# A change to a kernel

A Trainium2 kernel in raw Bass. Each change is traced through the code before it is run; then its result is given, and at the end why.

## The inputs

From the reference program:

~~~python
D_MODEL = 1024
BATCH = 1
SEQ = 256
DEPTH = 1
HEAD_DIM = 64
DIL_GROUPS = ((128, 1), (512, 4), (2048, 16))
N_DIL_GROUPS = 3
A_HEADS_PER_GROUP = 4
A_HEADS = N_DIL_GROUPS * A_HEADS_PER_GROUP
A_WIDTH = A_HEADS * HEAD_DIM
A_OUT = A_HEADS_PER_GROUP * HEAD_DIM
SB_HEADS = 8
SB_WIDTH = SB_HEADS * HEAD_DIM
BLOCK = 128
ROPE_THETA = 10000.0
MEM_LEN = 256
X_HEADS = 4
X_HEAD_DIM = 128
X_WIDTH = X_HEADS * X_HEAD_DIM
D_FF = ((8 * D_MODEL // 3 + 127) // 128) * 128
CONV_WIDTH = 3
EPS = 1e-6
IN_COLS = 3 * A_WIDTH + 3 * SB_WIDTH + 2 * D_MODEL
DEPTH_2 = 2
CHUNK = 64
D_POOL = D_MODEL // 4
POOL_WINDOWS = (2, 4, 8, 16)
N_POOL_GROUPS = len(POOL_WINDOWS)
POOL_GROUP = D_POOL // N_POOL_GROUPS
D_GMLP = 3 * D_MODEL // 8
GMLP_HEADS = 4
GMLP_HEAD_DIM = D_GMLP // GMLP_HEADS
GMLP_BLOCK = 128
D_CONV = D_MODEL - D_POOL - D_GMLP
CONV_WIDTH_2 = 31
D_MIX = D_POOL + D_GMLP + D_CONV
D_IN = D_POOL + 2 * D_GMLP + 2 * D_CONV
D_FF_2 = 2816
N_EXPERTS = 8
TOP_K = 2
def setup_inputs(seed=0):
    out = dict(first_inputs(seed))
    for name, value in second_inputs(seed + 1).items():
        if name != "x":
            out[name + "_2"] = value
    return out
def setup_inputs(seed=0):
    import zlib
    import numpy as np
    out = dict(_drawn_inputs(seed))
    spreads = {}
    factors = {'b_gate': 8.0,
     'ln_x_g': 4.219,
     'ln_mem_g': 7.967,
     'ln_ffn_g': 6.452,
     'conv_b': 8.0,
     'gm_norm_g_2': 3.542,
     'conv_ln_b_2': 3.648,
     'conv_pw_b_2': 2.989}
    for name, (base, spread) in spreads.items():
        noise = np.random.default_rng([zlib.crc32(name.encode()), seed]).standard_normal(out[name].shape)
        drawn = base * np.exp(spread * noise) if base else spread * noise
        out[name] = __import__('jax').numpy.asarray(drawn.astype(out[name].dtype))
    for name, factor in factors.items():
        out[name] = (out[name] * factor).astype(out[name].dtype)
    return out
~~~

## The kernel

This version passes the check below. Parts that the changes do not touch are left out, as marked.

~~~python
from contextlib import ExitStack
import numpy as np
import concourse.bass as bass
from concourse import mybir
F = mybir.dt.float32
FR = mybir.dt.float32r
I32 = mybir.dt.int32
ALU = mybir.AluOpType
ACT = mybir.ActivationFunctionType
AX = mybir.AxisListType.X
CAP = 128
NEG = -1.0e30
# ... lines 13 to 60 left out
        for to in range(256):
# ... lines 62 to 85 left out
    def op(self, fn, *waits, inc=True):
        self.wait(*waits)
        if inc:
            self.n += 1
            self.items.append(lambda e: fn(e).then_inc(self.sem, 1))
        else:
            self.items.append(fn)
        return (self.sem, self.n)
# ... lines 94 to 111 left out
class Banks:
    def __init__(self, banks):
        self.aps, self.free, self.order, self.at = banks, [[] for _ in banks], list(range(len(banks))), 0
    def use(self, order):
        self.order, self.at = list(order), 0
# ... lines 117 to 120 left out
def program(nc, x, mem, consts, w, out, cap):
    ctx = ExitStack()
    with ctx:
        def sem(name):
            return ctx.enter_context(nc.semaphore(name))
        def at(name, shape, off, dt=F):
            n = int(np.prod(shape[1:])) * 4
            assert off + n <= nc.sbuf_usable_end, (name, off, n)
            return nc.alloc_sbuf_tensor_at(name, shape, dt, offset=off)
        arena = nc.sbuf_bytes_remaining() if callable(nc.sbuf_bytes_remaining) else nc.sbuf_bytes_remaining
        base = nc.sbuf_usable_end - arena
        base += -base % 32
        KB = 1024
        splitH = [at(f"splitH{i}", [128, 2048], base + 16 * KB * i, FR) for i in range(3)]
        splitL = [at(f"splitL{i}", [128, 2048], base + 16 * KB * i + 8 * KB, FR) for i in range(3)]
        b0 = base + 48 * KB
        raw = [at(f"raw{i}", [128, 2048], b0 + 8 * KB * i) for i in range(5)]
        splitH.append(at("splitH3", [128, 2048], b0 + 24 * KB, FR))
# ... lines 139 to 146 stand in the diff
        cb = at("cb", [128, 256], b0)
        prm = at("prm", [128, 512], b0 + KB)
        sm = at("sm", [128, 256], b0 + 3 * KB)
        ph = b0 + 4 * KB
        ident, ones = cb[:, 0:128], cb[:, 128:256]
        banks = [ctx.enter_context(nc.psum_tensor(f"bank{i}", [128, 512], F)) for i in range(8)]
        ps = Banks(banks)
        pe, act, dve, pool, sp = (Queue(sem(n)) for n in ("s_pe", "s_act", "s_dve", "s_pool", "s_sp"))
        engines = [pe, act, dve, pool]
        def fence():
            toks = [q.now() for q in engines]
            for q in engines:
                q.wait(*[t for t in toks if t[1]])
            return [t for t in toks if t[1]]
        small = [Count(sem(f"s_small{i}")) for i in range(60)]
# ... lines 162 to 246 left out
        class Weights:
            def __init__(self, between):
# ... lines 249 to 254 left out
                self.ready = {}
# ... lines 256 to 296 left out
            def split_half(self, q):
# ... lines 298 to 300 left out
                a = act.op(lambda e: e.activation(h[:, o], r[:, o], ACT.Copy), landed)
                d = dve.op(lambda e: e.tensor_tensor(l[:, o], r[:, o], h[:, o].bitcast(F), ALU.subtract), a, landed)
                self.halves[q] = [a, d]
                if q == 1:
                    self.user[0] = 0
                    self.ready[0] = self.halves[0] + self.halves[1]
                    self.slots[s] = (r, self.slots[s][1], self.ready[0])
# ... lines 308 to 312 left out
            def begin_split(self):
# ... lines 314 to 324 left out
                a = act.op(lambda e: e.activation(h[:, 0:size], r[:, 0:size], ACT.Copy), self.landed[n], over)
                def residual():
# ... lines 327 to 329 left out
                    self.ready[n] = [a, d]
# ... lines 331 to 338 left out
            def take(self, key, depth=None):
# ... lines 340 to 349 left out
                return v[0], v[1], self.ready[n], n
# ... lines 351 to 362 left out
            return e.matmul(o, ll, rh, start=False, stop=stop)
        def chunks_of(product, kcs, by, ready, *waits):
            if by is None or not pe.news([by[b] for _, b in kcs]):
                def f(e):
                    for q, (a, b) in enumerate(kcs):
                        last = product(e, q, a, b)
                    return last
                return pe.op(f, ready, *waits)
            for q, (a, b) in enumerate(kcs):
                t = pe.op(lambda e, q=q, a=a, b=b: product(e, q, a, b), ready, by[b], *waits)
            return t
        def wstat(W_, o, nH, nL, m, kcs, start, stop, *waits, by=None):
            H, L, ready, _ = W_
            def product(e, q, a, b):
# ... lines 377 to 382 stand in the diff
                return mm3(e, o, nH[:, b, tb * 128:(tb + 1) * 128], nL[:, b, tb * 128:(tb + 1) * 128],
                           H[:, a, cols[0]:cols[1]], L[:, a, cols[0]:cols[1]],
                           start and q == 0, stop and q == len(kcs) - 1)
            return chunks_of(product, kcs, by, ready, *waits)
        def k8(t):
            return t[:, :].rearrange("p (c n) -> p c n", c=8)
        nAH, nAL, nBH, nBL = k8(RAH), k8(RAL), k8(RBH), k8(RBL)
        def split_from_psum(h, l, src, *waits, scale=None):
            a = act.op(lambda e: e.activation(h, src, ACT.Copy) if scale is None else
                       e.activation(h, src, ACT.Identity, scale=scale), *waits)
            if scale is None:
                d = dve.op(lambda e: e.tensor_tensor(l, src, h.bitcast(F), ALU.subtract), a, *waits)
            else:
                d = dve.op(lambda e: e.scalar_tensor_tensor(l, src, scale, h.bitcast(F), ALU.mult,
# ... lines 397 to 405 left out
        def newton(cols, t):
# ... lines 407 to 412 left out
            for _ in range(3):
# ... lines 414 to 440 left out
        def unit_rows(src, scr, r, tr):
            got = {}
            for q, c0, c1 in ((dve, 0, 256), (act, 640, 1024), (dve, 256, 640)):
                ts = []
                for tb in range(2):
# ... lines 446 to 448 left out
                    else:
                        ts.append(act.op(lambda e, tb=tb, c0=c0, c1=c1: e.activation(
                            scr[:, tb, c0:c1], src[:, tb, c0:c1], ACT.Copy, scale=r[:, tb:tb + 1]), tr[tb]))
# ... lines 452 to 454 left out
        def norm_cols(scr, ts, gname, g0, H, L, *waits, ks=range(8)):
            got = []
            for k in ks:
                b = ps.take()
                def f(e, b=b, k=k):
                    for tb in range(2):
                        last = e.transpose(banks[b][:, tb * 128:tb * 128 + 128],
                                           scr[:, tb, k * 128:(k + 1) * 128], ident)
                    return last
                t = pe.op(f, ts[k], ps.free[b])
                g = split_from_psum(H[:, k, :], L[:, k, :], banks[b][:, 0:256], t, *waits,
# ... lines 466 to 469 left out
        def norm_T(src, scr, gname, g0, H, L, slot, *waits):
            ts = norm_rows(src, scr, slot, *waits)
            got = norm_cols(scr, ts, gname, g0, H, L, *waits)
# ... lines 473 to 482 left out
        def param_loads(which, row, eng):
            loads = []
            for name, k in which:
# ... lines 486 to 498 left out
        def cload(t, first, last, eng=None):
# ... lines 500 to 528 left out
        def over_columns(R, D, td, *waits):
            b = ps.take()
            def f(e):
                for tb in range(2):
                    last = e.matmul(banks[b][:, 128 * tb:128 * tb + 128], ones, D[:, tb, :], start=True, stop=True)
                return last
            t = pe.op(f, td, lc, ps.free[b])
            tR = act.op(lambda e: e.activation(R[:, :], banks[b][:, 0:256], ACT.Copy), t, *waits)
# ... lines 537 to 540 left out
            def f(e):
                for tb in range(2):
                    last = e.transpose(banks[b][:, tb * 128:tb * 128 + 128], src[:, tb, k * 128:(k + 1) * 128], ident)
                return last
            return b, pe.op(f, ps.free[b], lc, *waits)
        def split_rows(bt, gname, H, L, k):
            b, t = bt
            g = split_from_psum(H[:, k, :], L[:, k, :], banks[b][:, 0:256], t, tprm, scale=pcol(gname, k))
# ... lines 549 to 561 left out
        tprm.append(act.op(lambda e, b=b: e.activation(prm[:, 0:16], banks[b][:, 0:16], ACT.Copy), t))
        ps.free[b] = list(tprm)
        turned += [turn_rows(X, k, lx) for k in range(2, 7)]
        nx = [split_rows(turned[k], "ln_mix_g", nAH, nAL, k) for k in range(4)]
        turned.append(turn_rows(X, 7, lx))
        W.split_half(0)
        nx += [split_rows(turned[k], "ln_mix_g", nAH, nAL, k) for k in range(4, 8)]
# ... lines 569 to 573 left out
        def other_params():
            b = ps.take()
            def f(e):
                for i in range(4):
                    last = e.transpose(banks[b][:, i * 128:(i + 1) * 128], stage[:, i, :], ident)
                return last
            t = pe.op(f, rest, ps.free[b])
            tp = act.op(lambda e: e.activation(prm[:, 16:512], banks[b][:, 16:512], ACT.Copy), t)
# ... lines 582 to 592 left out
        yTH = at("yTH", [128, 6, 256], ph + 60 * KB, FR)
        yTL = at("yTL", [128, 6, 256], ph + 66 * KB, FR)
        all8 = [(k, k) for k in range(8)]
        def evac(dst, src, *waits, eng=act):
            if eng is act:
                return act.op(lambda e: e.activation(dst, src, ACT.Copy), *waits)
# ... lines 599 to 615 left out
        Wt = W.take("qk", 1)
# ... lines 617 to 619 left out
        for ks in (all8[:4], all8[4:]):
            pair_t = [wstat(first, banks[pair[m]][:, 0:256], nAH, nAL, m, ks, ks[0][0] == 0, ks[0][0] == 4,
                            ps.free[pair[m]], by=parts) for m in range(2)]
# ... lines 623 to 635 left out
        for unit in range(2, 12):
# ... lines 637 to 639 left out
            t = wstat(Wt, banks[b][:, 0:256], nAH, nAL, unit % 2, all8, True, True, ps.free[b], by=nx)
# ... lines 641 to 668 left out
        def put(dstf, toks, r, tr):
            def g(tb, src, t):
                toks.append(act.op(lambda e: e.activation(dstf(tb), src, ACT.Copy, scale=r[:, tb:tb + 1]), t, tr[tb]))
# ... lines 672 to 674 left out
        for s, _ in enumerate(v_proj("va", 512, put(lambda tb: vA[:, tb, 0:512], va_t, rx, trx), nAH, nAL, nx)):
# ... lines 676 to 685 left out
        Wt = W.take("va2")
        for tb in range(2):
            b = ps.take()
            t = tstat(Wt, banks[b][:, 0:256], nAH, nAL, tb, all8, (0, 256), True, True, ps.free[b])
            va_t.append(act.op(lambda e, b=b, tb=tb: e.activation(
                vA[:, tb, 512:768], banks[b][:, 0:256], ACT.Copy, scale=rx[:, tb:tb + 1]), t, trx[tb]))
# ... lines 692 to 697 left out
        def fill_b():
            for s in range(4):
                Wt = W.take("qkb")
                for m in range(2):
                    u = 2 * s + m
                    b = ps.take()
                    t = wstat(Wt, banks[b][:, 0:256], nAH, nAL, m, all8, True, True, ps.free[b])
# ... lines 705 to 710 left out
            yield from v_proj("vb", 512, put(lambda tb: vB[:, tb, :], vb_t, rx, trx), nAH, nAL, nx)
# ... lines 712 to 726 left out
        def attn_a():
# ... lines 728 to 730 left out
            for i in range(len(its) + 2):
                if i < len(its):
                    j, tb = its[i]
                    W_ = 128 * (tb + 1)
# ... lines 735 to 739 left out
                    def f(e, W_=W_, heads=heads, place=place, tb=tb):
                        for g, h in heads:
                            b, c = place(g)
                            p0 = (h % 2) * 64
                            last = e.matmul(banks[b][:, c:c + W_], qA[p0:p0 + 64, h // 2, tb * 128:tb * 128 + 128],
                                            kA[p0:p0 + 64, h // 2, 0:W_], start=True, stop=True)
                        return last
                    need = [qk_ready[h // 2] for _, h in heads] + [qk_ready[6 + h // 2] for _, h in heads]
# ... lines 748 to 764 left out
                    n = 3 * W_
# ... lines 766 to 770 left out
                if 1 <= i <= len(its):
# ... lines 772 to 776 left out
                    def f(e, S=S, nblk=nblk, bk=bk):
                        for x_ in range(nblk):
                            last = e.transpose(banks[bk[x_ // 4]][:, (x_ % 4) * 128:(x_ % 4) * 128 + 128],
                                               S[:, x_ * 128:(x_ + 1) * 128], ident)
                        return last
                    t = pe.op(f, st[q], [ps.free[b] for b in bk])
                    free[q % 2] = [t]
                    ev = []
                    for y_, b in enumerate(bk):
                        n = min(4, nblk - 4 * y_) * 128
                        ev.append(evac(Pt[:, 512 * y_:512 * y_ + n], banks[b][:, 0:n], t, st.get(("v", q - 2))))
                        ps.free[b] = [ev[-1]]
                    st[("t", q)] = ev
# ... lines 790 to 794 left out
                    def f(e, Pt=Pt, j=j, tb=tb, b=b):
                        blocks = [(g, sb) for g in range(3) for sb in range(tb + 1)]
                        for x_, (g, sb) in enumerate(blocks):
                            h = 4 * g + j
                            last = e.matmul(banks[b][(j % 2) * 64:(j % 2) * 64 + 64, tb * 128:tb * 128 + 128],
                                            vA[:, sb, h * 64:(h + 1) * 64], Pt[:, x_ * 128:(x_ + 1) * 128],
                                            start=(x_ == 0), stop=(x_ == len(blocks) - 1))
                        return last
# ... lines 803 to 811 left out
        def weave(main, filler, n=1):
            at_ = 0
            for _ in main:
# ... lines 815 to 818 left out
            for _ in filler:
# ... lines 820 to 833 left out
                        def f(e, b=b, p0=p0, i=i):
                            e.matmul(banks[b][:, 0:256], kB[p0:p0 + 64, i, 0:128], qB[p0:p0 + 64, i, :],
                                     start=True, stop=True)
                            return e.matmul(banks[b][:, 256:384], kB[p0:p0 + 64, i, 128:256],
                                            qB[p0:p0 + 64, i, 128:256], start=True, stop=True)
# ... lines 839 to 855 left out
                        def f(e, b=b, l=l, n=n):
                            e.matmul(banks[b][:, 0:384], suf, l[:, n:n + 384], start=True, stop=False)
                            return e.matmul(banks[b][:, 128:256], ones, l[:, n + 256:n + 384], start=False,
                                            stop=True)
# ... lines 860 to 871 left out
                    def f(e, aT=aT, b=b, q=q):
                        for p0, n, h in ((0, 0, 2 * q), (64, 384, 2 * q + 1)):
                            e.matmul(banks[b][p0:p0 + 64, 0:256], vB[:, 0, h * 64:(h + 1) * 64],
                                     aT[:, n:n + 256], start=True, stop=False)
                            last = e.matmul(banks[b][p0:p0 + 64, 128:256], vB[:, 1, h * 64:(h + 1) * 64],
                                            aT[:, n + 256:n + 384], start=False, stop=True)
                        return last
# ... lines 879 to 891 left out
        def fill_gates():
            for s in range(4):
                for q, key in enumerate(("ga", "gb")):
                    Wt = W.take(key, 2)
                    for m in range(2):
                        u = 2 * s + m
                        b = ps.take()
                        t = wstat(Wt, banks[b][:, 0:256], nAH, nAL, m, all8, True, True, ps.free[b])
# ... lines 900 to 917 left out
        Wt = W.take("bra")
# ... lines 919 to 925 left out
        for s in range(4):
# ... lines 927 to 948 left out
            ta = act.op(lambda e, h=h, v=v: e.activation(h, v, ACT.Copy), tm_, mixf)
# ... lines 950 to 954 left out
        def down(Wt, nH, nL, kcs, start, stop, *waits, by=None, acc=(0, 1, 2, 3)):
            got = []
            for i, b in enumerate(acc):
                half = i % 2
                got.append(tstat(Wt, banks[b][:, :], nH, nL, i // 2, kcs, (512 * half, 512 * half + 512),
                                 start, stop, ps.free[b] if start else None, *waits, by=by))
# ... lines 961 to 993 left out
        class Lazy:
            def __init__(self, gcol, H, L, rows, home, table):
                self.gcol, self.H, self.L, self.rows, self.table = gcol, H, L, rows, table
# ... lines 997 to 1003 left out
                def f(e):
                    for tb in range(2):
                        last = e.transpose(banks[b][:, tb * 128:tb * 128 + 128],
                                           X[:, tb, k * 128:(k + 1) * 128], ident)
                    return last
                self.tp = pe.op(f, self.tx[0][k // 4], self.tx[1][k // 4], ps.free[b])
                return self.tp
            def split(self, k, b, t):
                self.n[k] = split_from_psum(self.H[:, k, :], self.L[:, k, :], banks[b][:, 0:256], t,
                                            scale=self.gcol(k))
                ps.free[b] = self.n[k]
            def last_slab(self, Wt, nH, nL, kcs, *waits, by=None, acc=(0, 1, 2, 3), spare=(4, 5, 6, 7)):
                self.tx = ([None, None], [None, None])
                self.acc, self.spare = acc, spare
                def bank(i):
                    h = i % 2
                    return tstat(Wt, banks[acc[i]][:, :], nH, nL, i // 2, kcs, (512 * h, 512 * h + 512),
                                 False, True, *waits, by=by)
# ... lines 1022 to 1053 left out
            def first_pair(self, Wt, bk):
                nH, nL = self.H, self.L
                for m in range(2):
                    wstat(Wt, banks[bk[m]][:, 0:256], nH, nL, m, all8[:4], True, False, ps.free[bk[m]], by=self.n)
                self.later()
                tt = [wstat(Wt, banks[bk[m]][:, 0:256], nH, nL, m, all8[4:], False, True, by=self.n)
                      for m in range(2)]
                W.release(Wt[3], tt[1])
                return tt
            def spread(self):
                R, D, td = self.R, self.D, self.td
                b = ps.take()
                def f(e):
                    for tb in range(2):
                        last = e.matmul(banks[b][:, 128 * tb:128 * tb + 128], ones, D[:, tb, :],
                                        start=True, stop=True)
                    return last
                t = pe.op(f, td, ps.free[b])
                self.tR = act.op(lambda e: e.activation(R[:, :], banks[b][:, 0:256], ACT.Copy), t)
                ps.free[b] = [self.tR]
            def second_pair(self, Wt, bk, between=None):
                tt = [wstat(Wt, banks[bk[0]][:, 0:256], self.H, self.L, 0, all8, True, True, ps.free[bk[0]], by=self.n)]
# ... lines 1076 to 1078 left out
                tt.append(wstat(Wt, banks[bk[1]][:, 0:256], self.H, self.L, 1, all8, True, True, ps.free[bk[1]],
                                by=self.n))
                W.release(Wt[3], tt[1])
                return tt
            def scaled(self, dst, src, *waits):
                return dve.op(lambda e: e.tensor_tensor(dst, src, self.R[:, :], ALU.mult), self.tR, *waits)
# ... lines 1085 to 1087 left out
        lz = Lazy(gain("ln_x_g", 0), nAH, nAL, Rows(0), ph + 50 * KB, ACT.Exp)
        for s in range(4):
            Wt = W.take("wo", 2 if s == 3 else 3)
            kcs = [(0, 2 * s), (1, 2 * s + 1)]
            if s < 3:
                t = down(Wt, mixH, mixL, kcs, s == 0, False, by=n1, acc=acc_wo)
                W.release(Wt[3], t[3])
            else:
                lz.last_slab(Wt, mixH, mixL, kcs, by=n1, acc=acc_wo, spare=(0, 1, 2, 3))
        ps.use([4, 5, 6, 7, 0, 1, 2, 3])
        q_t = {}
        tt = []
        bk = [ps.take() for _ in range(4)]
        tt += lz.first_pair(W.take("xq", 1), bk[0:2])
        tt += lz.second_pair(W.take("xq", 1), bk[2:4])
        for u in range(4):
            q_t[u] = lz.scaled(qB[:, u, :], banks[bk[u]][:, 0:256], tt[u])
# ... lines 1105 to 1113 left out
                def f(e, b=b, i=i):
                    for tb in range(2):
                        last = e.matmul(banks[b][:, 256 * tb:256 * tb + 256], qB[:, i, tb * 128:tb * 128 + 128],
                                        kX[:, i, :], start=True, stop=True)
                    return last
# ... lines 1119 to 1138 left out
                def f(e, b=b, q=q):
                    for mb in range(2):
                        for tb in range(2):
                            last = e.transpose(banks[b][:, 256 * mb + 128 * tb:256 * mb + 128 * tb + 128],
                                               SC[q % 2][:, 256 * tb + 128 * mb:256 * tb + 128 * mb + 128], ident)
                    return last
# ... lines 1145 to 1151 left out
                def f(e, b=b, q=q):
                    for mb in range(2):
                        last = e.matmul(banks[b][:, 0:256], vX[:, mb, q * 128:(q + 1) * 128],
                                        PT[q % 2][:, 256 * mb:256 * mb + 256], start=(mb == 0), stop=(mb == 1))
                    return last
# ... lines 1157 to 1162 left out
        for s in range(2):
            Wt = W.take("xo", 3 - s)
            kcs = [(0, 2 * s), (1, 2 * s + 1)]
            if s < 1:
                t = down(Wt, yTH, yTL, kcs, True, False, by=o_t)
                W.release(Wt[3], t[3])
            else:
                uH = at("uH", [128, 8, 256], ph + 12 * KB, FR)
                uL = at("uL", [128, 8, 256], ph + 46 * KB, FR)
                lz = Lazy(gain("ln_ffn_g", 0), uH, uL, Rows(0), ph + 43 * KB, ACT.Silu)
                lz.last_slab(Wt, yTH, yTL, kcs, by=o_t)
# ... lines 1174 to 1190 left out
        py = at("py", [128, 2, 256], ph + 59 * KB)
# ... lines 1192 to 1194 left out
        rtH = at("rtH", [128, 8, 8], ph + 72 * KB + 256, FR)
        rtL = at("rtL", [128, 8, 8], ph + 72 * KB + 512, FR)
# ... lines 1197 to 1216 left out
        def ffn(lz, conv, nxt, loads):
            hfree = {i: None for i in range(4)}
            gfree = {0: None, 1: None}
            hT = {}
            t = None
            nn = []
            ps.use([0, 2, 1, 3, 4])
            def opening(early, G, V, Y, ev):
# ... lines 1225 to 1228 left out
                def scale(q):
                    bk, tt = early[q]
                    for m in range(2):
                        rows[q, m] = lz.scaled(up[q][m][:, :], banks[bk[m]][:, 0:256], tt[m])
# ... lines 1233 to 1256 left out
                ev[1] = dve.op(lambda e: e.tensor_tensor(Y[:, :, :], G[:, :, :], V[:, :, :], ALU.mult),
                               end[1, 0], end[1, 1], tg)
                return rest
            for i in range(12):
# ... lines 1261 to 1264 left out
                if i < 11:
                    G, V, Y = fb[i % 2], fb[2 + i % 2], fb[4 + i % 2]
                    ev = {}
                    early = []
                    if i == 0:
                        bk = [ps.take() for _ in range(4)]
                        early.append((bk[0:2], lz.first_pair(W.take("ug", 1), bk[0:2])))
                        Wt = W.take("uv", 1)
                        if conv:
                            ps.use([4, 5, 6, 7])
                            ts = unit_rows(X, scr, lz.r, lz.tr)
                            def left():
                                nn.extend(norm_cols(scr, ts, "ln_ffn_g", 0, nAH, nAL, ks=range(4))[0])
                            early.append((bk[2:4], lz.second_pair(Wt, bk[2:4], left)))
                            nn.extend(norm_cols(scr, ts, "ln_ffn_g", 0, nAH, nAL, ks=range(4, 8))[0])
                            rest_of_split = opening(early, G, V, Y, ev)
                        else:
                            early.append((bk[2:4], lz.second_pair(Wt, bk[2:4])))
                            nn.extend(lz.n)
                    for which, key in enumerate(("ug", "uv")):
                        if i == 0:
                            bk, tt = early[which]
                        else:
# ... lines 1288 to 1301 stand in the diff
                                else:
                                    tq = dve.op(lambda e, G=G, Y=Y, m=m, src=src: e.tensor_tensor(Y[:, m, :], G[:, m, :], src, ALU.mult),
                                                tq, ev[0], gfree[i % 2])
                                ev[which].append(tq)
                            if i > 0 and (which == 0 or i < 10):
                                W.ahead(2)
                            continue
                        if i == 0:
                            continue
                        D = (G, V)[which]
                        last = []
                        for m in range(2):
                            ch = 22 * which + 2 * i + m
                            src, tq = banks[bk[m]][:, 0:256], tt[m]
                            wc = [prm[:, CW + 44 * k + ch:CW + 44 * k + ch + 1] for k in range(3)]
                            ta = act.op(lambda e, D=D, m=m, src=src, wc=wc, ch=ch: e.activation(
                                D[:, m, :], src, ACT.Identity, bias=pcol("conv_b", ch), scale=wc[2]),
                                tq, gfree[i % 2])
# ... lines 1320 to 1324 left out
                        if which == 0:
                            ev[0] = act.op(lambda e, G=G: e.activation(G[:, :, :], G[:, :, :], ACT.Silu), last)
                        else:
                            ev[1] = dve.op(lambda e, G=G, V=V, Y=Y: e.tensor_tensor(
                                Y[:, :, :], G[:, :, :], V[:, :, :], ALU.mult), last, ev[0], gfree[i % 2])
                        if which == 0 or i < 10:
# ... lines 1331 to 1334 left out
                    ta = act.op(lambda e, h=h, yf=yf: e.activation(h, yf, ACT.Copy), ev[1], hfree[i % 4])
                    tl = dve.op(lambda e, h=h, l=l, yf=yf: e.tensor_tensor(l, yf, h.bitcast(F), ALU.subtract), ta)
                    gfree[i % 2] = [ta, tl]
                    if conv and i == 0:
# ... lines 1339 to 1354 left out
        class BothRows(Rows):
# ... lines 1356 to 1380 left out
            def residual(self):
                t = newton([[stat(q, 0, tb) for q in (0, 5, 6)] for tb in range(2)], self.t1)
                return lambda: [act.op(lambda e, tb=tb: e.activation(X[:, tb, :], xg[:, tb, :], ACT.Copy,
# ... lines 1384 to 1390 left out
        nxt = Lazy(lambda k: gg[:, k:k + 1], nAH, nAL, both, ph + 70 * KB, ACT.Sigmoid)
        tx = ffn(lz, True, nxt, first_loads)
        lz, ll, lcn = nxt, got["layer"], got["band"]
        def mixers(l, lz, ll, tx, nxt):
# ... lines 1395 to 1420 left out
            def some_taps(n):
                for _ in range(n):
                    next(dve_taps, None)
            def glu(u, bk, tt):
                t = lz.scaled(sgc[:, u, :], banks[bk[1]][:, 0:256], tt[1])
                ps.free[bk[1]] = [t]
                t = act.op(lambda e: e.activation(sgc[:, u, :], sgc[:, u, :], ACT.Sigmoid), t)
                t = lz.scaled(sgc[:, u, :], sgc[:, u, :], t)
                th[u] = dve.op(lambda e: e.tensor_tensor(hc[:, u, 32:288], banks[bk[0]][:, 0:256], sgc[:, u, :],
                                                         ALU.mult), tt[0], t, hz)
                ps.free[bk[0]] = [th[u]]
            bk = [ps.take() for _ in range(4)]
            tt = lz.first_pair(W.take("mc", 1), bk[0:2])
            tt += lz.second_pair(W.take("mc", 1), bk[2:4])
            ps.use([4, 5, 6, 7, 0, 2, 1, 3])
            glu(1, bk[0:2], tt[0:2])
            W.ahead(1)
            some_taps(3)
            glu(2, bk[2:4], tt[2:4])
# ... lines 1440 to 1442 left out
            tt = [wstat(Wt, banks[bk[m]][:, 0:256], nAH, nAL, m, all8, True, True, ps.free[bk[m]], by=ndy)
                  for m in range(2)]
            W.release(Wt[3], tt[1])
            some_taps(6)
            glu(0, bk, tt)
            if l == 0:
                scale_residual = lz.rows.residual()
            def put_r(dstf, toks, *waits):
                def g(tb, src, t):
                    toks.append(act.op(lambda e: e.activation(dstf(tb), src, ACT.Copy, scale=lz.r[:, tb:tb + 1]),
# ... lines 1453 to 1456 left out
            for _ in v_proj("mv", 384, put_r(lambda tb: vn[:, tb, :], tv), nAH, nAL, ndy):
# ... lines 1458 to 1463 left out
            for _ in v_proj("mu", 384, put_r(lambda tb: uu[:, tb, :], tu), nAH, nAL, ndy):
                some_taps(5)
            b = ps.take()
            def f(e, b=b):
                for h in range(4):
                    last = e.transpose(banks[b][:, h * 128:(h + 1) * 128], wsr[:, h, :], ident)
                return last
# ... lines 1471 to 1480 left out
            for tb in range(2):
                b = ps.take()
                t = tstat(Wt, banks[b][:, 0:256], nAH, nAL, tb, all8, (0, 256), True, True, ps.free[b])
# ... lines 1484 to 1494 left out
                def f(e, b=b, m=m):
                    for q in range(2):
                        o, g = banks[b][64 * q:64 * q + 64, :], 2 * m + q
                        e.matmul(o[:, 0:256], at_rows[:, 0, 64 * g:64 * g + 64], band[:, g, 0:256],
                                 start=True, stop=False)
                        last = e.matmul(o[:, 128:256], at_rows[:, 1, 64 * g:64 * g + 64], band[:, g, 256:384],
                                        start=False, stop=True)
                    return last
# ... lines 1503 to 1508 left out
                def f(e, b=b, tb=tb):
                    for h in range(4):
                        last = e.matmul(banks[b][:, 96 * h:96 * h + 96], wsT[:, h, :],
                                        vn[:, tb, 96 * h:96 * h + 96], start=True, stop=True)
                    return last
# ... lines 1514 to 1522 left out
            def f(e, b=b):
                for k in range(31):
                    last = e.matmul(banks[b][:, 0:256], diag[:, k, :], hc[:, 0, 2 + k:258 + k],
                                    start=(k == 0), stop=(k == 30))
                return last
# ... lines 1528 to 1535 left out
                def f(e, b=b, m=m):
                    for q in range(2):
                        last = e.matmul(banks[b][64 * q:64 * q + 64, 0:256], plw[64 * q:64 * q + 64, m, :],
                                        py[64 * q:64 * q + 64, m, :], start=True, stop=True)
                    return last
# ... lines 1541 to 1546 left out
                def f(e, b=b, u=u):
                    for tb in range(2):
                        last = e.transpose(banks[b][:, 128 * tb:128 * tb + 128],
                                           yg[:, tb, 128 * u:128 * u + 128], ident)
                    return last
# ... lines 1552 to 1558 left out
                def f(e):
                    for u in range(3):
                        last = e.matmul(banks[b][:, 0:256], ones, src[:, u, :], start=(u == 0), stop=(u == 2))
                    return last
                return b, pe.op(f, ps.free[b], *waits)
            Wt = W.take("mo", 0)
            down(Wt, catH, catL, [(0, 0), (1, 1)], True, False, by=cat)
# ... lines 1566 to 1568 left out
            def down_half(tb, kcs):
                for i in (2 * tb, 2 * tb + 1):
                    tstat(Wt, banks[i][:, :], catH, catL, tb, kcs, (512 * (i % 2), 512 * (i % 2) + 512), False, False,
                          by=cat)
# ... lines 1573 to 1583 left out
            def f(e, b=b):
                for tb in range(2):
                    for u in range(3):
                        last = e.matmul(banks[b][:, 2 * tb:2 * tb + 2], sq[:, u, 128 * tb:128 * tb + 128],
                                        ones[:, 0:2], start=(u == 0), stop=(u == 2))
                return last
            t = pe.op(f, td, ps.free[b])
            down(Wt, catH, catL, [(1, 3)], False, False, by=cat)
# ... lines 1592 to 1601 left out
            def f(e, b=b):
                for tb in range(2):
                    last = e.matmul(banks[b][:, 128 * tb:128 * tb + 128], ones, rs[:, tb, 0:128],
                                    start=True, stop=True)
                return last
# ... lines 1607 to 1609 left out
            down(Wt, catH, catL, [(0, 4)], False, False, by=cat)
# ... lines 1611 to 1622 left out
                def f(e, b=b, u=u):
                    for k in range(3):
                        last = e.matmul(banks[b][:, 0:256], pww[:, k, 128 * u:128 * u + 128], sq[:, k, :],
                                        start=(k == 0), stop=(k == 2))
                    return last
# ... lines 1628 to 1638 left out
            down(Wt, catH, catL, [(1, 5)], False, False, by=cat)
            W.release(Wt[3], pe.now())
            Wt = W.take("mo", 2)
            nxt.last_slab(Wt, catH, catL, [(0, 6), (1, 7)], by=cat)
# ... lines 1643 to 1648 left out
        nxt = Lazy(gain("norm2_g_2", 0), nAH, nAL, Rows(0), ph + 43 * KB, ACT.Silu)
        mixers(0, lz, ll, tx, nxt)
        lz, tx = nxt, nxt.tx
# ... lines 1652 to 1656 left out
        nxt = Lazy(gain("norm1_g_2", 8), nAH, nAL, Rows(0), ph + 70 * KB, ACT.Sigmoid)
        tx = ffn(lz, False, nxt, second_loads)
        lz, ll, lg, lr, lc2 = nxt, got["layer"], got["grow"], got["rt"], got["c2"]
        t_rtH = act.op(lambda e: e.activation(rtH[:, :, :], rt[:, :, :], ACT.Copy), lr)
# ... lines 1661 to 1664 left out
        lz = nxt
# ... lines 1666 to 1669 left out
        Pm = at("Pm", [128, 2, 256], ph + 18 * KB, FR)
        Pt = [at(f"Pt{i}", [128, 512], ph + (13, 20)[i] * KB, FR) for i in range(2)]
        hTH = [at(f"hTH{i}", [128, 512], ph + 22 * KB + 4 * KB * i, FR) for i in range(2)]
        hTL = [at(f"hTL{i}", [128, 512], ph + 24 * KB + 4 * KB * i, FR) for i in range(2)]
        yH = at("yH", [128, 1024], ph + 30 * KB, FR)
        yL = at("yL", [128, 1024], ph + 34 * KB, FR)
        sg = [at(f"sg{i}", [128, 512], ph + 38 * KB + 4 * KB * i) for i in range(2)]
        hh = [at(f"hh{i}", [128, 512], ph + 40 * KB + 4 * KB * i) for i in range(2)]
        iota, before, tie, eidx = c2[:, 0:128], c2[:, 128:256], c2[:, 256:320], c2[:, 320:328]
# ... lines 1679 to 1685 left out
            def f(e, b=b, half=half):
                for k in range(4 * half, 4 * half + 4):
                    last = mm3(e, banks[b][0:8, 0:256], rtH[:, k, :], rtL[:, k, :], nBH[:, k, :], nBL[:, k, :],
                               k == 0, k == 7)
                return last
# ... lines 1691 to 1693 left out
        t = act.op(lambda e, b=b: e.activation(lgT[0:8, :], banks[b][0:8, 0:256], ACT.Copy), t)
        ps.free[b] = [t]
# ... lines 1696 to 1699 left out
        def f(e, b=b):
            for tb in range(2):
                last = e.transpose(banks[b][:, 8 * tb:8 * tb + 8], lgT[0:8, 128 * tb:128 * tb + 128],
                                   ident[0:8, 0:8])
            return last
        t = pe.op(f, t, ps.free[b])
        lgf = row_load(grow[:, :], w["final_g_2"], 1024, txg)
        tokH = RAH[:, :].rearrange("p (b d) -> p b d", b=2)
        tokL = RAL[:, :].rearrange("p (b d) -> p b d", b=2)
        L = rr[:, 0:16].rearrange("p (t e) -> p t e", t=2)
# ... lines 1710 to 1718 left out
        ps.free[b] = [t]
        lj = L.unsqueeze(2).broadcast_to([128, 2, 8, 8])
        le = L.unsqueeze(3).broadcast_to([128, 2, 8, 8])
# ... lines 1722 to 1730 left out
        lz.r, lz.tr = lz.rows.finish(tn)
        trh = [[act.op(lambda e, o=o, tb=tb: e.activation(tokH[:, tb, o], scr[:, tb, o], ACT.Copy,
# ... lines 1733 to 1735 left out
        def f(e):
            e.matmul(banks[b][:, 0:8], before, sel[:, 0, :], start=True, stop=True)
            e.matmul(banks[b][:, 8:16], before, sel[:, 1, :], start=True, stop=False)
            return e.matmul(banks[b][:, 8:16], ones, sel[:, 0, :], start=False, stop=True)
        tp = pe.op(f, tsel, lc2, ps.free[b])
        bn = 0
        def f(e):
            e.matmul(banks[bn][:, 0:8], ones, sel[:, 0, :], start=True, stop=False)
            return e.matmul(banks[bn][:, 0:8], ones, sel[:, 1, :], start=False, stop=True)
        tn = pe.op(f, tsel, ps.free[bn])
        ps.free[bn] = [tn]
        t = dve.op(lambda e: e.scalar_tensor_tensor(rr[:, 48:64], banks[b][:, 0:16], 1000.0, rr[:, 32:48],
                                                    ALU.add, ALU.mult), tp)
        ps.free[b] = [t]
# ... lines 1750 to 1756 left out
        def behind_first_gather():
            W.grow([at("rawx_scr", [128, 2048], ph)], [trh, lrow])
            t = [dve.op(lambda e, tb=tb: e.tensor_scalar(L[:, tb, :], L[:, tb, :], lz.r[:, tb:tb + 1], None,
                                                         ALU.mult), tl, lz.tr[tb]) for tb in range(2)]
            tm1 = dve.op(lambda e: e.tensor_reduce(m1, L, AX, ALU.max, negate=True), t)
            t = [act.op(lambda e, tb=tb: e.activation(gate[:, tb, :], L[:, tb, :], ACT.Exp,
# ... lines 1763 to 1773 left out
        xgH = [RBH[:, 0:1024], RBH[:, 1024:2048], at("xgH2", [128, 1024], ph + 62 * KB, FR)[:, :]]
        xgL = [RBL[:, 0:1024], RBL[:, 1024:2048], at("xgL2", [128, 1024], ph + 66 * KB, FR)[:, :]]
        xgH, xgL = ([v.rearrange("p (c s) -> p c s", c=8) for v in q] for q in (xgH, xgL))
        misc = Banks(banks)
        misc.free = ps.free
        def experts(jobs, posof, gateof, ready0, gates0, between=None):
# ... lines 1780 to 1782 left out
            gfree = {}
# ... lines 1784 to 1787 left out
            def turn_picks(p):
                b = misc.take()
                def f(e):
                    for j in pairs[p]:
                        for tb in range(2):
                            o = 256 * (j % 2) + 128 * tb
                            last = e.transpose(banks[b][:, o:o + 128],
                                               Pm[:, tb, 128 * (j % 2):128 * (j % 2) + 128].bitcast(F), ident)
                    return last
# ... lines 1797 to 1799 left out
                ps.free[b] = [act.op(lambda e: e.activation(Pt[p % 2][:, 0:n], banks[b][:, 0:n], ACT.Copy), t, busy)]
                for j in pairs[p]:
                    st["pt", j] = ps.free[b]
            def collect(p, n, low, *waits):
                b = misc.take()
                src, dst = (tokL, xgL) if low else (tokH, xgH)
                w_ = 128 * len(pairs[p])
                def f(e):
                    for c in range(2):
                        for tb in range(2):
                            d = 128 * (2 * n + c)
                            last = e.matmul(banks[b][:, 256 * c:256 * c + w_], src[:, tb, d:d + 128], Pm[:, tb, 0:w_],
                                            start=(tb == 0), stop=(tb == 1))
                    return last
                t = pe.op(f, st["p", p], ps.free[b], *waits)
                st["gathered", p] = t
                def evict():
                    got = []
                    for j in pairs[p]:
# ... lines 1819 to 1821 left out
                        if low:
                            g = dve.op(lambda e, o=o, sv=sv: e.tensor_copy(o, sv), *wt)
                        else:
                            g = act.op(lambda e, o=o, sv=sv: e.activation(o, sv, ACT.Copy), *wt)
# ... lines 1826 to 1841 left out
                def f(e, b=b, half=half):
                    e.matmul(banks[b][:, :], placed(j, tb), yH[:, 512 * half:512 * half + 512], start=True, stop=False)
                    return e.matmul(banks[b][:, :], placed(j, tb), yL[:, 512 * half:512 * half + 512], start=False,
                                    stop=True)
# ... lines 1846 to 1854 left out
                        def f(e, bb=bb, o=o, y=y, start=start):
                            for tb in range(2):
                                last = e.matmul(banks[bb[tb]][:, :], placed(j, tb), y[:, o], start=start, stop=not start)
                            return last
# ... lines 1859 to 1863 left out
            def turn(q):
                b = misc.take()
                def f(e, b=b, q=q):
                    for k in range(4):
                        last = e.transpose(banks[b][:, 128 * k:128 * k + 128],
                                           hh[q % 2][:, 128 * k:128 * k + 128], ident)
                    return last
                t = pe.op(f, st[("h", q)], ps.free[b])
                gfree[("h", q % 2)] = [t]
                st[("ht", q)] = split_from_psum(hTH[q % 2][:, :], hTL[q % 2][:, :], banks[b][:, :], t,
                                                gfree.get(("t", q % 2)))
# ... lines 1875 to 1882 left out
            for n in range(4):
                high = collect(0, n, False, hrow[n // 2])
                low = collect(0, n, True, lrow_[n // 2])
# ... lines 1886 to 1891 left out
            for c in range(len(chunks) + 1):
                held = []
                if c < len(chunks):
                    j, i = chunks[c]
                    bk = {}
                    for which, key in enumerate(("moe_wg_2", "moe_wu_2")):
                        b = ps.take()
                        for s in range(2):
                            H, Lw, rdy, n = W.take(key)
                            def f(e, b=b, s=s, H=H, Lw=Lw, j=j):
                                for k in range(4):
                                    kk = 4 * s + k
                                    last = mm3(e, banks[b][:, :], xgH[j % 3][:, kk, :], xgL[j % 3][:, kk, :],
                                               H[:, k, :], Lw[:, k, :], s == 0 and k == 0, s == 1 and k == 3)
                                return last
# ... lines 1907 to 1936 left out
                if c > 0:
# ... lines 1938 to 1940 left out
                    for s in range(2):
                        H, Lw, rdy, n = W.take("moe_wd_2")
# ... lines 1943 to 1946 left out
                        def f(e, some, s=s, H=H, Lw=Lw, q=q, i=i):
                            for k, half in some:
                                kk = 2 * s + k
                                last = mm3(e, banks[half][:, :], hTH[q % 2][:, 128 * kk:128 * kk + 128],
                                           hTL[q % 2][:, 128 * kk:128 * kk + 128],
                                           H[:, k, 512 * half:512 * half + 512],
                                           Lw[:, k, 512 * half:512 * half + 512],
                                           i == 0 and s == 0 and k == 0, i == 6 and s == 1 and k == 1)
                            return last
# ... lines 1956 to 2066 left out
            def f(e):
                with e.If(overflow[q] > 0):
                    for item in inner:
                        item(e)
                with e.Else():
                    if n1 > n0:
                        e.wait_ge(q.sem, n0)
                        e.sem_inc(q.sem, n1 - n0)
                    for count, inc in dmas.items():
                        if count.n > inc:
                            e.wait_ge(count.sem, count.n - inc)
                        e.sem_inc(count.sem, inc)
# ... lines 2079 to 2089 left out
        def _(e):
# ... lines 2091 to 2093 left out
        def _(e):
# ... lines 2095 to 2097 left out
        def _(e):
# ... lines 2099 to 2101 left out
        def _(e):
# ... lines 2103 to 2105 left out
        def _(e):
# ... lines 2107 to 2127 left out
~~~

## The check

Each version is built for the chip and then run in the instruction-level simulator with its race detector on. The run must end, and the outputs must be finite and agree with the reference within bounds. A version can fail by a data race, a semaphore race, a deadlock, NaN or inf, wrong values, a read of memory that it has not written, or a refusal by the build. The simulator fills memory that was never written with NaN and refuses most reads of bytes that still belong to an earlier tile.

## Change 1, to the kernel above

~~~diff
--- before.py
+++ after.py
@@ -139,8 +139,8 @@
         splitL.append(at("splitL3", [128, 2048], b0 + 32 * KB, FR))
         b0 += 40 * KB
         X = at("X", [128, 2, 1024], b0)
-        RAH = at("RAH", [128, 2048], b0 + 8 * KB, FR)
-        RAL = at("RAL", [128, 2048], b0 + 16 * KB, FR)
+        RA = at("RA", [128, 2, 2048], b0 + 8 * KB, FR)
+        RAH, RAL = RA[:, 0, :], RA[:, 1, :]
         RBH = at("RBH", [128, 2048], b0 + 24 * KB, FR)
         RBL = at("RBL", [128, 2048], b0 + 32 * KB, FR)
         b0 += 40 * KB
@@ -377,6 +377,19 @@
                 return mm3(e, o, H[:, a, m * 128:(m + 1) * 128], L[:, a, m * 128:(m + 1) * 128],
                            nH[:, b, :], nL[:, b, :], start and q == 0, stop and q == len(kcs) - 1)
             return chunks_of(product, kcs, by, ready, *waits)
+        def wstat_wide(W_, b, m, *waits):
+            H, L, ready, _ = W_
+            o = banks[b][:, :].rearrange("p (q t) -> p q t", q=2)
+            def f(e):
+                for k in range(8):
+                    h, l = H[:, k, m * 128:(m + 1) * 128], L[:, k, m * 128:(m + 1) * 128]
+                    if k:
+                        e.matmul(o[:, 0, :], l, nAH[:, k, :], start=False, stop=False)
+                    last = e.matmul(o, h, RA[:, :, 256 * k:256 * k + 256], start=k == 0, stop=k == 7)
+                    if k == 0:
+                        last = e.matmul(o[:, 0, :], l, nAH[:, k, :], start=False, stop=False)
+                return last
+            return pe.op(f, ready, *waits)
         def tstat(W_, o, nH, nL, tb, kcs, cols, start, stop, *waits, by=None):
             H, L, ready, _ = W_
             def product(e, q, a, b):
@@ -1288,14 +1301,23 @@
                             Wt = W.take(key, 2 if i < 10 else 1)
                             bk = [ps.take(), ps.take()]
                             tt = [wstat(Wt, banks[bk[m]][:, 0:256], nAH, nAL, m, all8, True, True,
-                                        ps.free[bk[m]], by=nn) for m in range(2)]
+                                        ps.free[bk[m]], by=nn) if conv else
+                                  wstat_wide(Wt, bk[m], m, ps.free[bk[m]], nn) for m in range(2)]
                             W.release(Wt[3], tt[1])
                         if not conv:
                             ev[which] = []
                             for m in range(2):
                                 src = up[which][m][:, :]
-                                tq = lz.scaled(src, banks[bk[m]][:, 0:256], tt[m], ev[0] if which else gfree[i % 2])
-                                ps.free[bk[m]] = [tq]
+                                if i == 0:
+                                    tq = lz.scaled(src, banks[bk[m]][:, 0:256], tt[m], ev[0] if which else None)
+                                    ps.free[bk[m]] = [tq]
+                                else:
+                                    low = act.op(lambda e, src=src, b=bk[m]: e.activation(
+                                        src, banks[b][:, 256:512], ACT.Copy), tt[m], gfree[(i + 1) % 2])
+                                    tq = dve.op(lambda e, src=src, b=bk[m]: e.tensor_tensor(
+                                        src, src, banks[b][:, 0:256], ALU.add), low, gfree[i % 2])
+                                    ps.free[bk[m]] = [low, tq]
+                                    tq = lz.scaled(src, src, tq)
                                 if which == 0:
                                     tq = act.op(lambda e, G=G, m=m, src=src: e.activation(G[:, m, :], src, ACT.Silu),
                                                 tq, gfree[i % 2])
~~~

### Trace

1. The hunks.
- Hunk 1: `RAH` and `RAL` become the two halves of one tensor `RA` [128, 2, 2048], float32r, at `b0 + 8 * KB`.
- Hunk 2: new `wstat_wide`. Per chunk k it issues one 512-column matmul into a whole PSUM bank from `RA` and one 256-column matmul into columns 0:256.
- Hunk 3: for `conv` false and i > 0, `wstat_wide` replaces `wstat`. The eviction becomes `low` (ScalarE, bank columns 256:512 into `src`), an add (VectorE, columns 0:256), and `lz.scaled` in place. The wait `ev[0] if which else gfree[i % 2]` goes. For i = 0 it becomes `ev[0] if which else None`.

2. Layout of `RA`. It takes 2 × 2048 × 4 = 16384 bytes from `b0 + 8 KB`, ending at `b0 + 24 KB`, where `RBH` starts. `RAL` begins at +16 KB as before. All writers (`nAH`, `nAL` through `k8`, `tokH`, `tokL`) derive from the names `RAH` and `RAL`, so they now write under `RA`, the name `wstat_wide` reads. The second `ffn` call gets `Lazy(gain("norm2_g_2", 0), nAH, nAL, ...)`, whose `split` fills all eight chunks.

3. Operands. `RA[:, :, 256 * k:256 * k + 256]` has steps [2048, 2], [1, 256] inside a row of 4096 elements. At k = 7 it reads 1792:2048 of each half, which is in range. The output `o` is [128, 2, 256] fp32, 512 columns, 2 KiB. The Trainium skill's "PSUM — Partial Sum Buffer" allows one matmul output of at most one bank, and this fills exactly one. The add takes `src` from SBUF and one PSUM input, the most VectorE may take.

4. Accumulation. At k = 0 the wide matmul with `start=True` comes first, clears the bank's bits and writes all 512 columns: h·nH in 0:256, h·nL in 256:512. Then l·nH adds onto 0:256. For k = 1 to 7, l·nH and then the wide matmul add, with `stop` on the last at k = 7. No second `start` falls in the group. The two halves sum to hH + lH + hL. The body of `mm3` is mostly left out, so equality with its three terms rests on its arguments. The returned `last` is the final matmul, and matmuls complete in program order, so `tt[m]` covers the group.

5. TensorE waits. `wstat_wide` waits for `ready`, `ps.free[bk[m]]` and all of `nn`, which `nn.extend(lz.n)` filled at i = 0. The bank is released by `[low, tq]`, its only two readers. ScalarE and VectorE never read the bank together, because the add waits for `low`.

6. Case i = 0. `gfree = {0: None, 1: None}`, so the old wait for `which == 0` was already None. Nothing is lost.

7. Readers and writers of `src = up[which][m]`. The index has no i, so four buffers serve every trip. For `which == 0` the reader is the ScalarE Silu into G. For `which == 1` it is the VectorE multiply into Y. The first writer on a trip is now `low`, on ScalarE, waiting for `tt[m]` and `gfree[(i + 1) % 2]`. That entry is `[ta, tl]` of trip i − 1.

8. Does `low` follow the previous trip's readers? At i = 1 it waits for `gfree[0]`. `ta(0)` is a ScalarE instruction issued after both Silus of trip 0, and it waited for `ev[1]`, the two Y multiplies. `tl(0)` is on VectorE after them. At i = 5 it waits for `gfree[0]`, set at i = 4. At i = 10 it waits for `gfree[1]`, set at i = 9. Each wait is on a counter value above those readers' values, so the overwrite is ordered for all four buffers.

9. What did `ev[0]` guard for `which == 1`? The old write of `up[1][m]` waited for both Silus of the same trip i, which read `up[0][0]` and `up[0][1]`. For separate buffers a wait on trip i − 1 would have served, and the VectorE multiply that needs G waits for `ev[0]` itself. A wait on the same trip's Silus would matter if `up[1][m]` overlapped `up[0][*]`. The allocation of `up` lies in lines 1197 to 1216, which are left out.

10. Test of overlap on printed lines. In `opening`, `scale(q)` writes `up[q][m]` for both q with no wait besides `tR`, and the order of its calls is not printed. The wait also has another reading. In the old code at trip i, the write of `up[1][m]` follows the VectorE multiply of trip i − 1 that read it. `ev[0]` of trip i follows the scaled write of `up[0][m]`, which is later on VectorE's counter than that multiply. So `ev[0]` ordered that overwrite with no overlap needed. Step 8 supplies the same order through `gfree[(i + 1) % 2]`.

11. If the buffers did overlap, `low` for (1, m) is issued on ScalarE after Silu (0, 0) and (0, 1), with no semaphore on them. The ScalarE queue is strict FIFO, but that does not show the Silus complete before `low` writes. This possibility rests on unprinted lines and is carried as a risk only.

12. Chain within a trip, i = 1, `which = 0`, m = 0: `low` → add (waits `low`, `gfree[1]`, None here) → `scaled` (waits `tR` and the add) → Silu (waits `scaled`). Each read of `src` waits on its writer's token, including the VectorE pair, which "VectorE: DVE Perf Modes" says needs a semaphore. The add does not name `tt[m]`, but `low` completed only after waiting for it. `scaled` reads and writes the identical range.

13. Cycles. ScalarE order on trip i: low(0,0), Silu(0,0), low(0,1), Silu(0,1), low(1,0), low(1,1), `ta`. VectorE order: add and scaled for (0,0) and (0,1), then add, scaled and multiply for (1,0) and (1,1), then `tl`. Every token is returned by an `op` call made earlier in the program text, so each wait points backwards. `ps.use([0, 2, 1, 3, 4])` and lines 1261 to 1264 set the banks, and a reused bank waits on an earlier `[low, tq]`. No cycle forms.

14. Columns 256:512 of these banks are newly written. Every bank comes from `ps.take()` with its `ps.free` wait, the same ownership as columns 0:256. Later groups open with `start=True`, which clears the whole bank's bits on the 32-partition quadrants they write. The values differ only in the order of fp32 additions, since the scale by `R` applies to the sum.

15. Weighing. No printed line gives a certain fault. The riskiest new access is the ScalarE write `low` into `src`, closed by its wait on `gfree[(i + 1) % 2]`. The remaining risks are an overlap inside `up` after the loss of `ev[0]`, which would be a data race, and then a refusal of the three-dimensional float32r moving operand. The version is expected to pass.

Verdict before the run: it passes the check (chance of passing: 72 in 100).

### Result

The version passed the check.

## Why change 1 passed

A near version read memory that it had not written, or went out of bounds:

~~~text
RuntimeError: Attempt to read data for sbuf tensor RA_65 (id: 22) accessed memory that's potentially conflicting with
  - RAH_63 (line 129, 
~~~

From that version to this one:

~~~diff
--- before.py
+++ after.py
@@ -140,7 +140,6 @@
         b0 += 40 * KB
         X = at("X", [128, 2, 1024], b0)
-        RAH = at("RAH", [128, 2048], b0 + 8 * KB, FR)
-        RAL = at("RAL", [128, 2048], b0 + 16 * KB, FR)
         RA = at("RA", [128, 2, 2048], b0 + 8 * KB, FR)
+        RAH, RAL = RA[:, 0, :], RA[:, 1, :]
         RBH = at("RBH", [128, 2048], b0 + 24 * KB, FR)
         RBL = at("RBL", [128, 2048], b0 + 32 * KB, FR)
~~~

The easiest place to break was the name under which `wstat_wide` reads the split activations. Its wide matmul reads `RA[:, :, 256 * k:256 * k + 256]`, while the writers use `nAH` and `nAL`, built by `k8(RAH)` and `k8(RAL)`. The line `RAH, RAL = RA[:, 0, :], RA[:, 1, :]` makes both names views of `RA`, so every write is a write to the tensor that is read.

The near version kept `RAH` and `RAL` as separate tensors at `b0 + 8 * KB` and `b0 + 16 * KB` and laid `RA` over the same 16384 bytes. Nothing wrote under the name `RA`. The message shows this: a read of `RA_65` met memory "potentially conflicting with" `RAH_63`. The read is the wide matmul: `RA` is new in this change, and in the near version the diffs show no other use of it. The rule comes from the message and the check: the simulator refuses most reads of bytes that belong to another tensor, and this matmul's is one. The addresses are equal in both versions, so the near version would likely read the right data on a chip (not run).

The other exposed place is the ScalarE write `low` into `src`. Its wait on `gfree[(i + 1) % 2]`, the `[ta, tl]` of the previous trip, orders it after the Silu and multiply that last read `src`.

The trace in hindsight. Step 2 decided it: the writers derive from `RAH` and `RAL` and so write under `RA`. Step 8 closed the overwrite by `low`. Step 10 is false in one detail: `scale(q)` passes `tt[m]` to `lz.scaled`, so its writes wait for the matmuls as well as for `tR`. This does not change the step's conclusion. Several steps rested on left-out lines: step 2 on the calls of `split`, step 4 on the body of `mm3`, steps 9 to 11 on the allocation of `up`, step 13 on the bank setup. The result settles three doubts in the simulator: the detector found no race after `ev[0]` was dropped, the build took the three-dimensional float32r moving operand, and the summed halves agree with the reference. The chip was not run.

To carry over. When a change merges two fixed-offset SBUF tensors so that one operand spans both, check that the old names become views of the new tensor, so that the writers write under the name the new reader uses.
